# A change to a kernel

A Trainium2 kernel in Tile for eight cores. Each change is traced through the code before it is run; then its result is given, and at the end why.

## The inputs

From the reference program:

~~~python
D_MODEL = 1024
BATCH = 1
SEQ = 1024
DEPTH = 1
MEM_LEN = 256
RET_HEADS = 4
RET_HEAD_DIM = 128
RET_WIDTH = RET_HEADS * RET_HEAD_DIM
DIFF_HEADS = 4
DIFF_HALF_DIM = 64
DIFF_V_DIM = 2 * DIFF_HALF_DIM
DIFF_WIDTH = DIFF_HEADS * DIFF_V_DIM
MIX_WIDTH = RET_WIDTH + DIFF_WIDTH
IN_COLS = 4 * RET_WIDTH + 3 * DIFF_WIDTH
MEM_HEADS = 4
MEM_HEAD_DIM = D_MODEL // MEM_HEADS
D_FF = 2816
CHUNK = 128
Q_BLOCK = 128
EPS = 1e-6
NEG_BIG = -1e30
kernel_name = "hybrid_retention_diffattn_macaron"
_drawn_inputs = setup_float32
def setup_float32(seed: int = 0) -> dict:
    key = jax.random.key(0)
    ks = iter(jax.random.split(key, 40))
    def dense(fan_in, fan_out):
        return jax.random.normal(next(ks), (DEPTH, fan_in, fan_out), jnp.float32) * fan_in ** -0.5
    def gain(n):
        return 1.0 + 0.02 * jax.random.normal(next(ks), (DEPTH, n), jnp.float32)
    def small(n):
        return 0.1 * jax.random.normal(next(ks), (DEPTH, n), jnp.float32)
    return {
        "x": jax.random.normal(next(ks), (BATCH, SEQ, D_MODEL), jnp.float32),
        "mem": jax.random.normal(next(ks), (BATCH, MEM_LEN, D_MODEL), jnp.float32),
        "norm_ffn1": gain(D_MODEL),
        "ffn1_w1": dense(D_MODEL, D_FF),
        "ffn1_w3": dense(D_MODEL, D_FF),
        "ffn1_w2": dense(D_FF, D_MODEL),
        "norm_mix": gain(D_MODEL),
        "w_in": dense(D_MODEL, IN_COLS),
        "ret_norm": gain(RET_HEAD_DIM),
        "diff_q_norm": gain(DIFF_HALF_DIM),
        "diff_k_norm": gain(DIFF_HALF_DIM),
        "lambda_q1": small(DIFF_HALF_DIM),
        "lambda_k1": small(DIFF_HALF_DIM),
        "lambda_q2": small(DIFF_HALF_DIM),
        "lambda_k2": small(DIFF_HALF_DIM),
        "diff_norm": gain(DIFF_V_DIM),
        "w_out": dense(MIX_WIDTH, D_MODEL),
        "norm_mem_q": gain(D_MODEL),
        "norm_mem_kv": gain(D_MODEL),
        "mem_w_q": dense(D_MODEL, D_MODEL),
        "mem_w_kv": dense(D_MODEL, 2 * D_MODEL),
        "mem_q_norm": gain(MEM_HEAD_DIM),
        "mem_k_norm": gain(MEM_HEAD_DIM),
        "mem_w_o": dense(D_MODEL, D_MODEL),
        "norm_ffn2": gain(D_MODEL),
        "ffn2_w1": dense(D_MODEL, D_FF),
        "ffn2_w3": dense(D_MODEL, D_FF),
        "ffn2_w2": dense(D_FF, D_MODEL),
        "norm_out": gain(D_MODEL),
    }
def setup_float32(seed=0):
    import zlib
    import numpy as np
    out = dict(_drawn_inputs(seed))
    spreads = {}
    factors = {'norm_ffn1': 5.005,
     'ret_norm': 7.787,
     'diff_q_norm': 5.885,
     'diff_k_norm': 5.821,
     'lambda_k2': 3.257,
     'diff_norm': 6.088,
     'norm_mem_q': 8.0,
     'norm_mem_kv': 8.0,
     'mem_q_norm': 8.0,
     'mem_k_norm': 8.0,
     'norm_ffn2': 8.0,
     'norm_out': 2.736}
    for name, (base, spread) in spreads.items():
        noise = np.random.default_rng([zlib.crc32(name.encode()), seed]).standard_normal(out[name].shape)
        drawn = base * np.exp(spread * noise) if base else spread * noise
        out[name] = __import__('jax').numpy.asarray(drawn.astype(out[name].dtype))
    for name, factor in factors.items():
        out[name] = (out[name] * factor).astype(out[name].dtype)
    return out
def setup_inputs():
    return {k: jnp.asarray(v).astype(jnp.bfloat16) for k, v in setup_float32(0).items()}
~~~

## The kernel

This version passes the check below. Parts that the changes do not touch are left out, as marked.

~~~python
import numpy as np
import ml_dtypes
import concourse.bass as bass
from concourse import mybir
from concourse.libnrt import ArmIdentity
from concourse.replica_groups import get_dma_mask_from_physical
F32, F16, BF = mybir.dt.float32, mybir.dt.float16, mybir.dt.bfloat16
A, AF, AX = mybir.AluOpType, mybir.ActivationFunctionType, mybir.AxisListType
GROUPS = [list(range(8))]
EPS = 1e-6
def input_shard_spec():
    return {
        "x": (None, "core_a", None),
        "ffn1_w1": (None, None, ("core_b", "hbm")),
        "ffn1_w3": (None, None, ("core_b", "hbm")),
        "ffn1_w2": (None, ("core_b", "hbm"), None),
        "ffn2_w1": (None, None, ("core_b", "hbm")),
        "ffn2_w3": (None, None, ("core_b", "hbm")),
        "ffn2_w2": (None, ("core_b", "hbm"), None),
        "mem_w_kv": (None, None, ("core_a", "core_b", "hbm")),
    }
_ARMS = {ArmIdentity(k, n=128).logical: (k, ArmIdentity(k, n=128).pa) for k in range(128)}
def _target(arm, rank):
    base = arm.logical - arm.logical % 8
    phys, pa = _ARMS[base + rank]
    mask = get_dma_mask_from_physical(_ARMS[arm.logical][0], phys)
    return pa.pnc, pa.rid, mask
def kernel(tc, ins, outs):
# ... lines 29 to 31 left out
    V, S, G, T = nc.vector, nc.scalar, nc.gpsimd, nc.tensor
    def const(name, arr):
        return nc.inline_tensor(np.ascontiguousarray(arr), name=name)
# ... lines 35 to 69 left out
    ):
        def keep(shape, dt, name):
            return kp_.tile(shape, dt, name=name)
        def psum(shape, dt=F32):
            return pp.tile(shape, dt, name="ps", tag="ps")
        def psum2(shape, dt=F32):
            return pb.tile(shape, dt, name="pb", tag="pb")
        def warm(n, rhs):
            p = psum([128, 512])
            for _ in range(n):
                T.matmul(p[:], lhsT=rhs[:, 0:128], rhs=rhs, start=True, stop=True)
        def pow_rs(o, i, w):
            G.tensor_tensor(o, i, mhalf[:, 0:w], op=A.pow)
        mhalf = keep([128, 8], F32, "mhalf")
        V.memset(mhalf[:], -0.5)
        wz = keep([128, 512], BF, "wz")
# ... lines 86 to 91 left out
        xg = fpool.tile([128, 4, 1024], BF, name="xg")
        idf = keep([128, 128], F16, "idf")
        idb = keep([128, 128], BF, "idb")
        def gbc(name, key, eng=nc.sync, pool=None):
            t = (pool or kp_).tile([128, 1024], BF, name="gb_" + name)
            eng.dma_start(out=t[:], in_=ins[key][0:1, :].to_broadcast([128, 1024]))
            return t
        def load_x(t):
            nc.sync.dma_start(out=xg[:, t, :], in_=ins["x"][0, bass.ds((pid + (t + 1)) % 4 * 128, 128), :])
# ... lines 101 to 108 left out
        def load_ffn(which, after=None):
            a = kp_.tile([128, 8, 704], BF, name=f"w1_{which}", tag="w1")
            b = kp_.tile([128, 8, 704], BF, name=f"w3_{which}", tag="w3")
            c = kp_.tile([128, 6, 1024], BF, name=f"w2_{which}", tag="w2")
            if after is not None:
                V.tensor_copy(a[0:1, 0, 0:704:256], after(3))
                V.tensor_copy(b[0:1, 0, 0:704:256], after(3))
                V.tensor_copy(c[0:1, :, 0], after(6))
            ar = ins[f"ffn{which}_w1"][0].rearrange("(k p) f -> p k f", p=128)
            br = ins[f"ffn{which}_w3"][0].rearrange("(k p) f -> p k f", p=128)
            for c0, c1 in ((0, 256), (256, 512), (512, 704)):
                nc.sync.dma_start(out=a[:, :, c0:c1], in_=ar[:, :, c0:c1])
                nc.sync.dma_start(out=b[:, :, c0:c1], in_=br[:, :, c0:c1])
            cr = ins[f"ffn{which}_w2"][0]
            nc.sync.dma_start(out=c[:, 0:5, :], in_=cr[0:640, :].rearrange("(k p) d -> p k d", p=128))
            nc.sync.dma_start(out=c[0:64, 5, :], in_=cr[640:704, :])
            return a, b, c
        W1 = load_ffn(1)
        memt = fpool.tile([128, 2, 1024], BF, name="memt")
# ... lines 128 to 133 left out
        CR = {}
# ... lines 135 to 143 left out
        def wbank(key, c0, after=None):
            t = wbp.tile([128, 8, 512], BF, name="wb", tag="wb")
            if after is not None:
                G.tensor_copy(t[0:1, 0, 0:1], after)
            nc.sync.dma_start(out=t[:], in_=ins[key][0][:, c0:c0 + 512].rearrange("(k p) d -> p k d", p=128))
            return t
        win = {}
# ... lines 151 to 154 left out
        def rms_stat(src_list, name, n=1024):
            ss = keep([128, len(src_list)], F32, name + "_ss")
            for i, s in enumerate(src_list):
                junk = tp.tile([128, 1024], BF, name="junk", tag="junk")
# ... lines 159 to 168 left out
            return r
        def tr8(src, dst, ident, dt, copy):
            p = psum([128, 8, 128], dt)
            for k in range(8):
                T.transpose(p[:, k, :], src[:, k * 128:(k + 1) * 128], ident[:])
            copy(dst, p[:])
        def ffn_alloc(W, pool, y=None):
            a, b, c = W
            ab = pool.tile([128, 8, 128], BF, name="ab")
            G.tensor_copy(ab[:, :, 0:64], a[:, :, 640:704])
            G.tensor_copy(ab[:, :, 64:128], b[:, :, 640:704])
            h = pool.tile([128, 6, 512], F16, name="h")
            y = y or pool.tile([128, 4, 1024], F16, name="y")
            rx = pool.tile([128, 4, 1024], F16, name="rx")
            return ab, h, y, rx
        def ffn_act(h, t, p1, p3, rB, n=128):
            u = tp.tile([128, 512], F32, name="u", tag="u")
            V.tensor_tensor(u[0:n, :], p1, rB[0:n, :], op=A.mult)
            w = tp.tile([128, 512], F32, name="silu", tag="silu")
            S.activation(w[0:n, :], u[0:n, :], AF.Silu)
            V.tensor_tensor(u[0:n, :], w[0:n, :], p3, op=A.mult)
            G.tensor_tensor(h[0:n, t, :], u[0:n, :], rB[0:n, :], op=A.mult)
        def row_scale(p, r):
            T.matmul(p, lhsT=r[:].broadcast_to([128, 128]), rhs=id32[:], start=True, stop=True)
        def ffn_up(W, ab, h, rhs, t, rB):
            a, b, c = W
            if t == 5:
                p1 = psum([128, 512])
                for k in range(8):
                    T.matmul(p1[:], lhsT=ab[:, k, :], rhs=rhs(k), start=k == 0, stop=k == 7)
                ffn_act(h, 5, p1[0:64, :], p1[64:128, :], rB, 64)
                return
            p = psum2([128, 2, 512])
            for i, w in enumerate((a, b)):
                for k in range(8):
                    T.matmul(p[:, i, :], lhsT=w[:, k, t * 128:(t + 1) * 128], rhs=rhs(k), start=k == 0, stop=k == 7)
            ffn_act(h, t, p[:, 0, :], p[:, 1, :], rB)
        def ffn_down(c, h, y, rt, scale):
            for n in range(2):
                p = psum([128, 512])
                for t in range(6):
                    kk = 128 if t < 5 else 64
                    T.matmul(p[:], lhsT=h[0:kk, t, rt * 128:(rt + 1) * 128], rhs=c[0:kk, t, n * 512:(n + 1) * 512], start=t == 0, stop=t == 5)
                if n == 0:
                    S.activation(y[:, rt, 0:512], p[:], AF.Copy, scale=scale)
                else:
                    V.tensor_scalar(y[:, rt, 512:1024], p[:], scale, None, op0=A.mult)
        xT = fpool.tile([128, 8, 512], F16, name="xT")
        p13 = psum2([128, 2, 512])
        y = fpool.tile([128, 4, 1024], F16, name="y")
# ... lines 219 to 227 left out
        rB = fpool.tile([128, 512], F32, name="rB")
# ... lines 229 to 244 left out
        with tc.collective(replica_groups=GROUPS, shared_outs=[rx[:]], sems=1, alternate_barrier_sems=True) as cx:
# ... lines 246 to 251 left out
            for k in range(8):
# ... lines 253 to 256 left out
                T.matmul(px[k // 4][:, k % 4, :], lhsT=xg[:, 3, sl], rhs=idf2[:], start=False, stop=False)
            cx.wait_inc(cx.sems[0], 48, acquire=[rx[:]])
        kvs = keep([128, 1024], F16, "kvs")
        kva = keep([128, 8, 1024], F16, "kva")
        pc = psum([128, 32], BF)
        T.transpose(pc[:, 0:32], crow[:], idb[0:32, 0:32])
        colf = keep([128, 32], F32, "colf")
        V.tensor_copy(colf[:], pc[:])
        def col(key, n=1):
            return colf[:, CR[key]:CR[key] + n]
        gk = keep([128, 2], F32, "gk")
        V.tensor_tensor(gk[:], col("mem_q_norm", 2), col("mem_k_norm", 2), op=A.mult)
        V.tensor_scalar(gk[:], gk[:], 1.0 / 16.0, None, op0=A.mult)
        V.tensor_scalar(gk[:], gk[:], ccs[:, 8:9], ccs[:, 9:10], op0=A.mult, op1=A.add)
        gqk = keep([128, 1], F32, "gqk")
        V.scalar_tensor_tensor(gqk[:], col("diff_q_norm"), 0.125, col("diff_k_norm"), op0=A.mult, op1=A.mult)
        gdn = keep([128, 1], F32, "gdn")
        V.tensor_scalar(gdn[:], col("diff_norm"), 0.8, None, op0=A.mult)
        def kv_norms():
            kvp = psum([128, 4, 128], F16)
            for t in range(2):
                p, rm = pkv[:, t, :], rms[t]
                ss = keep([128, 1], F32, f"kv_ss{t}")
                junk = tp.tile([128, 1024], BF, name="junk", tag="junk")
                S.activation(junk[:, 0:256], p, AF.Square, scale=rm[:, 0:1], accum_out=ss[:])
                V.tensor_scalar(ss[:], ss[:], 1.0 / 256, epst[:, 0:1], op0=A.mult, op1=A.add)
                rk_ = keep([128, 1], F32, f"kv_r{t}")
                pow_rs(rk_[:], ss[:], 1)
                V.tensor_scalar(rk_[:], rk_[:], ccs[:, 8:9], ccs[:, 9:10], op0=A.mult, op1=A.add)
                V.tensor_tensor(rk_[:], rk_[:], rm[:], op=A.mult)
                V.tensor_scalar(kvs[:, t * 256:(t + 1) * 256], p, rk_[:, 0:1], None, op0=A.mult)
                for d in range(2):
                    T.transpose(kvp[:, d * 2 + t, :], kvs[:, t * 256 + d * 128:t * 256 + (d + 1) * 128], idf[:])
            for d in range(2):
                V.tensor_scalar(kvs[:, 512 + d * 256:512 + (d + 1) * 256], kvp[:, 2 * d:2 * d + 2, :].rearrange("p a b -> p (a b)"), gk[:, d:d + 1], None, op0=A.mult)
        def lam_const():
            lp = keep([128, 2, 64], F32, "lp")
            V.tensor_tensor(lp[:], lv[:, 0::2, :], lv[:, 1::2, :], op=A.mult)
            ls = keep([128, 2], F32, "ls")
            V.reduce_sum(ls[:], lp[:], axis=AX.X)
            le = keep([128, 2], F32, "le")
            S.activation(le[:], ls[:], AF.Exp)
            nl = keep([128, 1], F32, "nlam")
            V.tensor_tensor(nl[:], le[:, 1:2], le[:, 0:1], op=A.subtract)
            V.tensor_scalar(nl[:], nl[:], -0.2, None, op0=A.add)
            return nl
        def gcols(key, half):
            c0 = CR[key] + 4 * half
            return colf[:, c0:c0 + 4].unsqueeze(2).broadcast_to([128, 4, 128])
        def col_stat(src, name, eps=EPS, order=(0, 1)):
            sq = tp.tile([128, 8, 128], BF, name="sqT", tag="junk")
            for hf in order:
                S.activation(sq[:, 4 * hf:4 * hf + 4, :], src[hf], AF.Square)
            p = psum([128, 8])
            for i, k in enumerate(k for hf in order for k in range(4 * hf, 4 * hf + 4)):
                T.matmul(p[:, 0:1], lhsT=sq[:, k, :], rhs=onec[:], start=i == 0, stop=i == 7)
            ms = keep([128, 1], F32, name + "_ms")
            V.tensor_scalar(ms[:], p[:, 0:1], 1.0 / 1024, eps, op0=A.mult, op1=A.add)
            r = keep([128, 1], F32, name + "_r")
            pow_rs(r[:], ms[:], 1)
            return r
        x1T = kp_.tile([128, 8, 128], F32, name="x1T", tag="x1")
        xmT = keep([128, 8, 128], F16, "xmT")
# ... lines 320 to 322 left out
        for hf in range(2):
            V.tensor_tensor(xmT[:, 4 * hf:4 * hf + 4, :], px[hf][:], gcols("norm_mix", hf), op=A.mult)
        def proj(lhs, w):
            p = psum([128, 512])
            for k in range(8):
                T.matmul(p[:], lhsT=lhs[:, k, :], rhs=w[:, k, :], start=k == 0, stop=k == 7)
            return p
        r1 = col_stat([px[0][:], px[1][:]], "mix", 4 * EPS, (1, 0))
        for hf in range(2):
            S.activation(x1T[:, 4 * hf:4 * hf + 4, :], px[hf][:], AF.Copy, scale=0.5)
        r1sq = keep([128, 1], F32, "r1sq")
        V.tensor_scalar(r1sq[:], r1[:], r1[:, 0:1], 1.0 / 64, op0=A.mult, op1=A.mult)
        rsc = keep([128, 8], F32, "rsc")
        V.tensor_scalar(rsc[:], ccs[:, 0:8], r1[:, 0:1], None, op0=A.mult)
        for nme, c0 in (("rk", 512), ("rv", 1024), ("rg", 1536)):
            win[nme] = wbank("w_in", c0, rx[0:1, 0, 0:1])
        fa.__exit__(None, None, None)
        ba = tc.sbuf_pool(name="att", bufs=1, reuse_waits="tile")
        ap = ba.__enter__()
        lv = keep([128, 4, 64], BF, "lv")
        for i, key in enumerate(("lambda_q1", "lambda_k1", "lambda_q2", "lambda_k2")):
            nc.sync.dma_start(out=lv[:, i, :], in_=ins[key][0:1, :].to_broadcast([128, 64]))
        par = pid % 2
        mq = keep([128, 256], BF, "mq")
        m01 = keep([128, 256], BF, "m01")
        nc.sync.dma_start(out=mq[:], in_=d_mq[bass.ds(par * 128, 128), :])
        nc.sync.dma_start(out=m01[:], in_=d_m01[bass.ds(par * 128, 128), :])
        sel = keep([128, 32], F16, "sel")
        nc.sync.dma_start(out=sel[:], in_=d_sel[:, :])
        g_out = gbc("out", "norm_out")
        sd = ap.tile([128, 8, 384], F16, name="sd", tag="sd")
        rd = ap.tile([128, 8, 384], F16, name="rd")
        sr = kp_.tile([128, 8, 512], BF, name="sr", tag="w1")
        rr = kp_.tile([128, 8, 512], BF, name="rr", tag="w3")
        p4 = lambda p: p[:].rearrange("p (a b) -> p a b", a=4)
        qk = ap.tile([128, 8, 128], F16, name="qk", tag="qk")
        pqk, r8s, s8s = [], [], []
        for i, nme in enumerate(("dq", "dk")):
            p = proj(xmT, win[nme])
            sq = tp.tile([128, 8, 64], F32, name="sq", tag="silu")
            S.activation(sq[:].rearrange("p a b -> p (a b)"), p[:], AF.Square)
            s8 = keep([128, 8], F32, f"s8_{i}")
            V.reduce_sum(s8[:], sq[:], axis=AX.X)
            V.tensor_scalar(s8[:], s8[:], r1sq[:, 0:1], EPS, op0=A.mult, op1=A.add)
            pqk.append(p)
            s8s.append(s8)
        for i in range(2):
            r8 = keep([128, 8], F32, f"r8_{i}")
            pow_rs(r8[:], s8s[i][:], 8)
            r8s.append(r8)
        for i in range(2):
            r8, p = r8s[i], pqk[i]
            V.tensor_scalar(r8[:], r8[:], r1[:, 0:1], None, op0=A.mult)
            V.tensor_tensor(qk[:, 4 * i:4 * i + 4, :].rearrange("p h (m d) -> p (h m) d", m=2), p[:].rearrange("p (a b) -> p a b", a=8), r8[:].unsqueeze(2).broadcast_to([128, 8, 64]), op=A.mult)
        p = proj(xmT, win["dv"])
        for m in range(2):
            S.activation(sd[:, m::2, 256:384], p4(p), AF.Copy, scale=r1[:, 0:1])
        p = proj(xmT, win["rq"])
        qr = ap.tile([128, 4, 128], BF, name="qr")
        V.tensor_tensor(qr[:], p4(p), rsc[:, 0:4].unsqueeze(2).broadcast_to([128, 4, 128]), op=A.mult)
        pt = [psum([128, 4, 128], F16) for _ in range(2)]
        for k in range(8):
            T.transpose(pt[k // 4][:, k % 4, :], qk[:, k, :], idf[:])
        for m in range(2):
            S.activation(sd[:, m::2, 0:128], pt[0][:], AF.Copy, scale=gqk[:, 0:1])
            V.tensor_copy(sd[:, m::2, 128:256], pt[1][:])
        p = proj(xmT, win["rk"])
        kr = ap.tile([128, 4, 128], BF, name="kr")
        V.tensor_tensor(kr[:], p4(p), rsc[:, 4:8].unsqueeze(2).broadcast_to([128, 4, 128]), op=A.mult)
        with tc.collective(replica_groups=GROUPS, shared_outs=[rd[:], rr[:]], sems=2) as cx:
            i0 = cx.remote_dma_broadcast_einops(rd[:], sd[:], remote_sem=cx.sems[0], rearrange="R p S f -> S p R f")
            p = proj(xmT, win["rv"])
            for m in range(2):
                S.activation(sr[:, m::2, 384:512], p4(p), AF.Copy, scale=r1[:, 0:1])
            pt = [psum([128, 4, 128], BF) for _ in range(2)]
            for i, src in enumerate((qr, kr)):
                for k in range(4):
                    T.transpose(pt[i][:, k, :], src[:, k, :], idb[:])
            for m in range(2):
                S.copy(sr[:, m::2, 0:128], pt[0][:])
                V.tensor_copy(sr[:, m::2, 128:256], pt[1][:])
                G.tensor_copy(sr[:, m::2, 256:384], kr[:])
            i1 = cx.remote_dma_broadcast_einops(rr[:], sr[:], remote_sem=cx.sems[1], rearrange="R p S f -> S p R f")
            cx.wait_inc(cx.sems[0], i0, acquire=[rd[:]])
            cx.wait_inc(cx.sems[1], i1, acquire=[rr[:]])
        p = proj(xmT, win["rg"])
        sg = ap.tile([128, 512], F16, name="sg")
        S.activation(sg[:], p[:], AF.Silu, scale=r1[:, 0:1])
        sgT = ap.tile([128, 4, 128], F16, name="sgT")
        pt = psum([128, 4, 128], F16)
        for k in range(4):
            T.transpose(pt[:, k, :], sg[:, k * 128:(k + 1) * 128], idf[:])
        S.copy(sgT[:], pt[:])
        wkv = kp_.tile([128, 8, 256], BF, name="wkv", tag="w2")
        nc.sync.dma_start(out=wkv[:], in_=ins["mem_w_kv"][0].rearrange("(k p) d -> p k d", p=128))
        kvT = ap.tile([128, 2, 8, 128], F16, name="kvT", tag="aT")
        for t in range(2):
            tr8(kvg[:, t, :], kvT[:, t], idf, F16, V.tensor_copy)
        pkv = psum([128, 2, 256])
        for t in range(2):
            for k in range(8):
                T.matmul(pkv[:, t, :], lhsT=kvT[:, t, k, :], rhs=wkv[:, k, :], start=k == 0, stop=k == 7)
        epst = keep([128, 1], F32, "epst")
        V.tensor_copy(epst[:], rd[:, 0, 0:1])
        V.memset(epst[:], EPS)
        kv_norms()
        nlam = lam_const()
        gt = rr[0:1, 0, 0:1]
        wout = [wbank("w_out", 0, gt), wbank("w_out", 512, gt)]
        wq = [wbank("mem_w_q", 0, gt), wbank("mem_w_q", 512, gt)]
        KA = [ap.tile([66, 1024], F16, name=f"KA{a}", tag=f"KA{a}") for a in range(2)]
        QA = [ap.tile([66, 512], F16, name=f"QA{a}") for a in range(2)]
        for a in range(2):
            G.memset(QA[a][64:66, :], 1.0)
            nc.scalar.dma_start(out=KA[a][64:66, :], in_=d_aug[bass.ds(pid * 2, 2), :])
        for a in range(2):
            V.tensor_copy(KA[a][0:64, :].rearrange("p (r q) -> p r q", r=8), rd[64 * a:64 * a + 64, :, 128:256])
            src = rd[64 * a:64 * a + 64, :, 0:128].rearrange("p (s m) q -> p s m q", m=2)
            V.tensor_copy(QA[a][0:64, :].rearrange("p (s m q) -> p s m q", s=4, m=1), src[:, :, bass.ds(par, 1), :])
        odT = ap.tile([128, 4, 128], F16, name="odT")
        orT = ap.tile([128, 4, 128], F16, name="orT")
        rdo = ap.tile([128, 4, 128], F16, name="rdo")
        rro = ap.tile([128, 4, 128], F16, name="rro")
        def scores(s):
            w = 256 * (s + 1)
            P = ap.tile([128, 2, w], F16, name="P", tag=("P0", "P1", "P2", "sd")[s])
            nm = keep([128, 2], F32, f"nm{s}")
            l = keep([128, 2], F32, f"l{s}")
            for a in range(2):
                p = psum2([128, 1024]) if s >= 2 else psum([128, 512])
                for c0 in range(0, w, 512):
                    c1 = min(w, c0 + 512)
                    T.matmul(p[:, c0:c1], lhsT=QA[a][:, s * 128:(s + 1) * 128], rhs=KA[a][:, c0:c1], start=True, stop=c1 < w)
                T.matmul(p[:, w - 256:w], lhsT=idb[:], rhs=mq[:], start=False, stop=True)
                V.reduce_max(nm[:, a:a + 1], p[:, 0:w], axis=AX.X, negate=True)
                S.activation(P[:, a, 0:w], p[:, 0:w], AF.Exp, bias=nm[:, a:a + 1], accum_out=l[:, a:a + 1])
            return P, l
        def combine(s):
            P, l = a[s]
            w = 256 * (s + 1)
            nb = 2 * (s + 1)
            rl = keep([128, 2], F32, f"rl{s}")
            V.reciprocal(rl[:], l[:])
            cf = keep([128, 1], F32, f"cf{s}")
            V.scalar_tensor_tensor(cf[:], rl[:, 1:2], nlam[:, 0:1], l[:, 0:1], op0=A.mult, op1=A.mult)
            V.scalar_tensor_tensor(P[:, 0, 0:w], P[:, 1, 0:w], cf[:, 0:1], P[:, 0, 0:w], op0=A.mult, op1=A.add)
            pt = psum2([128, 8, 128], F16)
            for b in range(nb):
                T.transpose(pt[:, b, :], P[:, 0, b * 128:(b + 1) * 128], idf[:])
            aT = ap.tile([128, 8, 128], F16, name="aT", tag="aT" if s == 3 else f"aT{s % 2}")
            (S.copy if s % 2 else V.tensor_copy)(aT[:, 0:nb, :], pt[:, 0:nb, :])
            a[s] = aT, rl
        def values(s):
            aT, rl = a[s]
            nb = 2 * (s + 1)
            p = psum([128, 128])
            for b in range(nb):
                T.matmul(p[:], lhsT=aT[:, b, :], rhs=rd[:, b, 256:384], start=b == 0, stop=b == nb - 1)
            ss = keep([128, 1], F32, f"o_ss{s}")
            junk = tp.tile([128, 1024], BF, name="junk", tag="junk")
            S.activation(junk[:, 0:128], p[:], AF.Square, scale=rl[:, 0:1], accum_out=ss[:])
            V.tensor_scalar(ss[:], ss[:], 1.0 / 128, EPS, op0=A.mult, op1=A.add)
            dr = keep([128, 1], F32, f"o_r{s}")
            pow_rs(dr[:], ss[:], 1)
            on = ap.tile([128, 128], F16, name="on", tag=f"on{s}")
            V.tensor_scalar(on[:], p[:], dr[:, 0:1], rl[:, 0:1], op0=A.mult, op1=A.mult)
            a[s] = on
        def turn(s):
            pt2 = psum([128, 128], F16)
            T.transpose(pt2[:], a[s][:], idf[:])
            S.activation(odT[:, s, :], pt2[:], AF.Copy, scale=gdn[:, 0:1])
        ron = ap.tile([128, 4, 128], F16, name="ron")
        rqs = ap.tile([128, 4, 128], BF, name="rqs")
        st = ap.tile([128, 3, 128], BF, name="st")
        sc = ap.tile([128, 4, 2, 128], BF, name="sc", tag="sc")
        def ret_scores():
            src = rr[:, :, 0:128].rearrange("p (s m) q -> p s m q", m=2)
            V.tensor_copy(rqs[:].unsqueeze(2), src[:, :, bass.ds(par, 1), :])
            pS = psum([128, 3, 128])
            for s in range(1, 4):
                for m in range(2 * s):
                    T.matmul(pS[:, s - 1, :], lhsT=rr[:, m, 256:384], rhs=rr[:, m, 384:512], start=m == 0, stop=m == 2 * s - 1)
            S.copy(st[:], pS[:])
            for hf in range(2):
                p = psum([128, 2, 256])
                for s in range(2):
                    for b in range(2):
                        T.matmul(p[:, s, b * 128:(b + 1) * 128], lhsT=rr[:, 4 * hf + 2 * s + b, 128:256], rhs=rqs[:, 2 * hf + s, :], start=True, stop=True)
                V.tensor_tensor(sc[:, 2 * hf:2 * hf + 2].rearrange("p s b q -> p s (b q)"), p[:], m01[:].unsqueeze(1).broadcast_to([128, 2, 256]), op=A.mult)
        def ret_values():
            pO = psum([128, 4, 128])
            for s in range(4):
                for b in range(2):
                    T.matmul(pO[:, s, :], lhsT=sc[:, s, b, :], rhs=rr[:, 2 * s + b, 384:512], start=b == 0, stop=s == 0 and b == 1)
                if s:
                    T.matmul(pO[:, s, :], lhsT=rqs[:, s, :], rhs=st[:, s - 1, :], start=False, stop=True)
            bs = keep([128, 4, 6], F32, "bs")
            mv = keep([128, 4, 2], F32, "mv")
            for s in range(4):
                V.bn_stats(bs[:, s, :], pO[:, s, :])
                V.bn_aggr(mv[:, s, :], bs[:, s, :])
            gv = keep([128, 4], F32, "gv")
            V.tensor_scalar(gv[:], mv[:, :, 1], EPS, None, op0=A.add)
            gr = keep([128, 4], F32, "gr")
            pow_rs(gr[:], gv[:], 4)
            nmr = keep([128, 4], F32, "nmr")
            V.scalar_tensor_tensor(nmr[:], mv[:, :, 0], -1.0, gr[:], op0=A.mult, op1=A.mult)
            for s in range(4):
                S.activation(ron[:, s, :], pO[:, s, :], AF.Identity, scale=gr[:, s:s + 1], bias=nmr[:, s:s + 1])
        def ret_turn():
            pt = psum([128, 4, 128], F16)
            for s in range(4):
                T.transpose(pt[:, s, :], ron[:, s, :], idf[:])
            S.activation(orT[:], pt[:], AF.Copy, scale=col("ret_norm"))
        def owners(t):
            return sum(bin(_target(arm_, t)[2]).count("1") for arm_ in (ArmIdentity(q, n=128) for q in range(128)) if arm_.logical // 8 == 0 and arm_.logical % 2 == t % 2)
        assert all(owners(t) == 48 for t in range(8))
        G.tensor_copy(kva[0:1, 0, 0:1], gt)
        with tc.collective(replica_groups=GROUPS, shared_outs=[rdo[:], rro[:], kva[:]], sems=3, alternate_barrier_sems=True) as cx:
            def to_owner(dst, src, ss, sem):
                for arm in tc.SwitchCoreId([mybir.EngineType.Pool], n=128):
                    r = arm.logical % 8
                    for s in ss:
                        pnc, rid, mask = _target(arm, 2 * s + r % 2)
                        cx.remote_dma(dst[:, r // 2, :], src[:, s, :], remote_sem=sem, pid=pnc, routing_id=rid, dma_engine_mask=mask)
            kinc = cx.remote_dma_broadcast_einops(kva[:], kvs[:], remote_sem=cx.sems[2], repeat="R p f -> S p R f")
            a = {3: scores(3), 2: scores(2)}
            ret_scores()
            a[1] = scores(1)
            combine(3)
            ret_values()
            a[0] = scores(0)
            combine(2)
            values(3)
            combine(1)
            ret_turn()
            values(2)
            combine(0)
            turn(3)
            values(1)
            turn(2)
            values(0)
            to_owner(rro, orT, range(4), cx.sems[0])
            turn(1)
            turn(0)
            warm(4, orT[:].rearrange("p a b -> p (a b)"))
            to_owner(rdo, odT, range(4), cx.sems[1])
            cx.wait_inc(cx.sems[0], 48, acquire=[rro[:]])
            cx.wait_inc(cx.sems[2], kinc, acquire=[kva[:]])
            cx.wait_inc(cx.sems[1], 48, acquire=[rdo[:]])
        wo = [wbank("mem_w_o", 0, rdo[0:1, 0, 0:1]), wbank("mem_w_o", 512, rdo[0:1, 0, 0:1])]
        W2 = load_ffn(2, lambda n: rdo[0:1, 0, 0:n])
        def projT(w, rhs, k0=0, k1=8):
            ps = []
            for hf in range(2):
                p = psum([128, 4, 128])
                for c in range(4):
                    for k in range(k0, k1):
                        T.matmul(p[:, c, :], lhsT=w[hf][:, k, c * 128:(c + 1) * 128], rhs=rhs(k), start=k == k0, stop=k == k1 - 1)
                ps.append(p)
            return ps
        rg_ = ap.tile([128, 4, 128], F16, name="rgT")
        V.tensor_tensor(rg_[:], rro[:], sgT[:], op=A.mult)
        x1r = ap.tile([128, 8, 128], F32, name="x1r", tag="sr")
        ps = projT(wout, lambda k: rg_[:, k, :], 0, 4)
        for hf in range(2):
            V.tensor_tensor(x1r[:, 4 * hf:4 * hf + 4, :], ps[hf][:], x1T[:, 4 * hf:4 * hf + 4, :], op=A.add)
        x2T = ap.tile([128, 8, 128], F32, name="x2T", tag="sd")
        xqT = ap.tile([128, 8, 128], F16, name="xqT", tag="KA0")
        ps = projT(wout, lambda k: rdo[:, k - 4, :], 4, 8)
        for hf in range(2):
            sl = slice(4 * hf, 4 * hf + 4)
            V.tensor_tensor(x2T[:, sl, :], ps[hf][:], x1r[:, sl, :], op=A.add)
            V.tensor_tensor(xqT[:, sl, :], x2T[:, sl, :], gcols("norm_mem_q", hf), op=A.mult)
        r2 = col_stat([x2T[:, 0:4, :], x2T[:, 4:8, :]], "mq")
        q2T = ap.tile([128, 8, 128], F16, name="q2T", tag="KA1")
        sq2 = ap.tile([128, 8, 128], BF, name="sq2", tag="qk")
        ps = projT(wq, lambda k: xqT[:, k, :])
        for hf in range(2):
            sl = slice(4 * hf, 4 * hf + 4)
            V.tensor_copy(q2T[:, sl, :], ps[hf][:])
            S.activation(sq2[:, sl, :], ps[hf][:], AF.Square)
        pq = psum([128, 4])
        for h in range(4):
            for d in range(2):
                T.matmul(pq[:, h:h + 1], lhsT=sq2[:, 2 * h + d, :], rhs=onec[:], start=d == 0, stop=d == 1)
        r2q = keep([128, 1], F32, "r2q")
        V.tensor_scalar(r2q[:], r2[:], r2[:, 0:1], 1.0 / 256, op0=A.mult, op1=A.mult)
        qs = keep([128, 4], F32, "qs")
        V.tensor_scalar(qs[:], pq[:], r2q[:, 0:1], EPS, op0=A.mult, op1=A.add)
        qrs = keep([128, 4], F32, "qrs")
        pow_rs(qrs[:], qs[:], 4)
        V.tensor_scalar(qrs[:], qrs[:], r2[:, 0:1], None, op0=A.mult)
        warm(4, q2T[:, 0:4, :].rearrange("p a b -> p (a b)"))
        Pm = ap.tile([128, 4, 256], F16, name="Pm", tag="P2")
        Pn = ap.tile([128, 4, 256], F16, name="Pn", tag="P1")
        nb = keep([128, 4], F32, "nb")
        l4 = keep([128, 4], F32, "l4")
        pm = psum2([128, 4, 256])
        for h in range(4):
            for d in range(2):
                T.matmul(pm[:, h, :], lhsT=q2T[:, 2 * h + d, :], rhs=kva[:, h, 512 + d * 256:512 + (d + 1) * 256], start=d == 0, stop=d == 1)
        for hf in range(2):
            V.reduce_max(nb[:, 2 * hf:2 * hf + 2], pm[:, 2 * hf:2 * hf + 2, :], axis=AX.X, negate=True)
        V.tensor_tensor(nb[:], nb[:], qrs[:], op=A.mult)
        PmT = ap.tile([128, 8, 128], F16, name="PmT", tag="aT")
        oT = ap.tile([128, 8, 128], F16, name="oT", tag="aT0")
        pt = psum([128, 8, 128], F16)
        for h in range(4):
            S.activation(Pm[:, h, :], pm[:, h, :], AF.Exp, scale=qrs[:, h:h + 1], bias=nb[:, h:h + 1], accum_out=l4[:, h:h + 1])
            V.reciprocal(l4[:, h:h + 1], l4[:, h:h + 1])
            V.tensor_scalar(Pn[:, h, :], Pm[:, h, :], l4[:, h:h + 1], None, op0=A.mult)
# ... lines 635 to 638 left out
        for hh in range(2):
            p = psum([128, 4, 128])
            for h in range(2 * hh, 2 * hh + 2):
                for d in range(2):
# ... lines 643 to 645 left out
        x3T = kp_.tile([128, 8, 128], F32, name="x3T", tag="x1")
        xs = ap.tile([128, 8, 128], F16, name="xs", tag="sc")
        rBo = ap.tile([128, 128], F32, name="rBo")
        xTg = keep([128, 4, 8, 128], F16, "xTg")
        rBg = keep([128, 4, 128], F32, "rBg")
        ps = projT(wo, lambda k: oT[:, k, :])
        with tc.collective(replica_groups=GROUPS, shared_outs=[xTg[:], rBg[:]], sems=2, alternate_barrier_sems=True) as cx:
            def to_mates(dst, src, sem):
                for arm in tc.SwitchCoreId([mybir.EngineType.Pool], n=128):
                    r = arm.logical % 8
                    for j in range(4):
                        pnc, rid, mask = _target(arm, r - r % 4 + j)
                        cx.remote_dma(dst(r % 4), src, remote_sem=sem, pid=pnc, routing_id=rid, dma_engine_mask=mask)
            for hf in range(2):
                sl = slice(4 * hf, 4 * hf + 4)
                V.tensor_tensor(x3T[:, sl, :], ps[hf][:], x2T[:, sl, :], op=A.add)
                V.tensor_tensor(xs[:, sl, :], x3T[:, sl, :], gcols("norm_ffn2", hf), op=A.mult)
            to_mates(lambda j: xTg[:, j], xs[:], cx.sems[0])
            r3 = col_stat([x3T[:, 0:4, :], x3T[:, 4:8, :]], "f2")
            warm(6, xs[:, 4:8, :].rearrange("p a b -> p (a b)"))
            prb = psum([128, 128])
            row_scale(prb[:], r3)
            S.copy(rBo[:], prb[:])
            to_mates(lambda j: rBg[:, j, :], rBo[:], cx.sems[1])
            cx.wait_inc(cx.sems[0], 64, acquire=[xTg[:]])
            cx.wait_inc(cx.sems[1], 64, acquire=[rBg[:]])
        ba.__exit__(None, None, None)
        fb = tc.sbuf_pool(name="ffn2", bufs=1, reuse_waits="tile")
        fp2 = fb.__enter__()
        ab, h, y, rx = ffn_alloc(W2, fp2)
        gb = [fp2.tile([128, 4, 1024], BF, name=f"gb{g}") for g in range(2)]
        x3r = fp2.tile([32, 4, 1024], F16, name="x3r")
        for t in range(6):
            ffn_up(W2, ab, h, lambda k: xTg[:, :, k, :], t, rBg[:].rearrange("p j q -> p (j q)"))
        for g in gb:
            for rt in range(4):
                G.memset(g[:, rt, :], 0.0)
        x3f = fp2.tile([128, 8, 128], F16, name="x3f", tag="x3T")
        x3h = fp2.tile([128, 1024], F16, name="x3h")
        G.tensor_copy(x3f[:], x3T[:])
        p = psum([128, 8, 128], F16)
        for k in range(8):
            T.transpose(p[:, k, :], x3f[:, k, :], idf[:])
        V.tensor_copy(x3h[:], p[:].rearrange("p a b -> p (a b)"))
        W2d = W2[2]
        with tc.collective(replica_groups=GROUPS, shared_outs=[rx[:], x3r[:], gb[0][:], gb[1][:]], sems=9, alternate_barrier_sems=True) as cx:
            def to_group(dst, src, sem):
                for arm in tc.SwitchCoreId([mybir.EngineType.Pool], n=128):
                    r = arm.logical % 8
                    for j in range(4):
                        pnc, rid, mask = _target(arm, r - r % 4 + j)
                        cx.remote_dma(dst(r % 4), src(j), remote_sem=sem, pid=pnc, routing_id=rid, dma_engine_mask=mask)
            def finish(rt):
                ps = []
                ss = keep([32, 2], F32, f"fo_ss{rt}")
                for n in range(2):
                    sl = slice(n * 512, (n + 1) * 512)
                    p = psum([128, 512])
                    T.matmul(p[0:32, :], lhsT=idf[0:32, 0:32], rhs=x3r[:, rt, sl], start=True, stop=False)
                    T.matmul(p[0:32, :], lhsT=sel[:], rhs=rx[:, rt, sl], start=False, stop=True)
                    junk = tp.tile([128, 1024], BF, name="junk", tag="junk")
                    S.activation(junk[0:32, 0:512], p[0:32, :], AF.Square, accum_out=ss[:, n:n + 1])
                    ps.append(p)
                ms = keep([32, 1], F32, f"fo_ms{rt}")
                V.tensor_tensor(ms[:], ss[:, 0:1], ss[:, 1:2], op=A.add)
                V.tensor_scalar(ms[:], ms[:], 1.0 / 1024, EPS, op0=A.mult, op1=A.add)
                r4 = keep([32, 1], F32, f"fo_r{rt}")
                G.tensor_tensor(r4[:], ms[:], mhalf[0:32, 0:1], op=A.pow)
                yo = tp.tile([32, 1024], BF, name="yo", tag="xn")
# ... lines 715 to 717 left out
                return yo
            def gather(rt, yo):
                for arm in tc.SwitchCoreId([mybir.EngineType.Pool], n=128):
                    r = arm.logical % 8
                    pnc, rid, mask = _target(arm, 0)
                    j = r % 4
                    cx.remote_dma(gb[r // 4][32 * j:32 * j + 32, rt, :], yo[:], remote_sem=cx.sems[4 + rt], pid=pnc, routing_id=rid, dma_engine_mask=mask)
            def collect(rt):
                for arm in tc.SwitchCoreId([mybir.EngineType.Pool], n=128):
                    if arm.logical % 8 == 0:
                        tot = sum(bin(get_dma_mask_from_physical(_ARMS[arm.logical + q][0], _ARMS[arm.logical][0])).count("1") for q in range(8))
                        cx.wait_inc(cx.sems[4 + rt], tot, acquire=[gb[0][:, rt, :], gb[1][:, rt, :]])
                for g in range(2):
                    nc.sync.dma_start(out=out[0, 512 * g + 128 * rt:512 * g + 128 * rt + 128, :], in_=gb[g][:, rt, :])
            to_group(lambda i: x3r[:, i, :], lambda j: x3h[32 * j:32 * j + 32, :], cx.sems[8])
            yos = {}
            for rt in range(4):
                ffn_down(W2d, h, y, rt, 0.5)
                to_group(lambda i: rx[32 * i:32 * i + 32, rt, :], lambda j: y[32 * j:32 * j + 32, rt, :], cx.sems[rt])
                if rt == 0:
                    cx.wait_inc(cx.sems[8], 64, acquire=[x3r[:]])
                if rt >= 2:
                    gather(rt - 2, yos[rt - 2])
                cx.wait_inc(cx.sems[rt], 64, acquire=[rx[:, rt, :]])
                if rt >= 1:
                    yos[rt - 1] = finish(rt - 1)
# ... lines 744 to 753 left out
~~~

## The check

Each version is built for the chip and then run in the instruction-level simulator with its race detector on. The run must end, and the outputs must be finite and agree with the reference within bounds. A version can fail by a data race, a semaphore race, a deadlock, NaN or inf, wrong values, a read of memory that it has not written, or a refusal by the build. The simulator fills memory that was never written with NaN and refuses most reads of bytes that still belong to an earlier tile. Tile gives a tile its slot at its first write; tiles of one tag take their slots in the order in which the code first writes them, while other ready work may be reordered; a deadlock over slots is found when the kernel is built. The race detector takes semaphore waits and drains, with what follows from them, as order. Queue order serves between TensorE's matmuls and transposes, except in the row-tile case below; on another engine it does not order a compute instruction's write after an earlier compute instruction's read, whatever the distance. It also counts as data races, when nothing orders them, two engines on one PSUM bank and 32-partition quadrant, reads included; two matmuls from different row tiles of one tiling mode into one bank and quadrant; and two Pool instructions in which different Q7 cores both read or both write the same 16 partitions, the cores being counted from each operand's start partition. A wait on an engine's compute instruction covers its earlier compute instructions. Most reads of SBUF or PSUM bytes last written under another tensor's name are refused, padding included.

## Change 1, to the kernel above

~~~diff
--- before.py
+++ after.py
@@ -284,11 +284,11 @@
                 pow_rs(rk_[:], ss[:], 1)
                 V.tensor_scalar(rk_[:], rk_[:], ccs[:, 8:9], ccs[:, 9:10], op0=A.mult, op1=A.add)
                 V.tensor_tensor(rk_[:], rk_[:], rm[:], op=A.mult)
-                V.tensor_scalar(kvs[:, t * 256:(t + 1) * 256], p, rk_[:, 0:1], None, op0=A.mult)
+                S.activation(kvs[:, t * 256:(t + 1) * 256], p, AF.Copy, scale=rk_[:, 0:1])
                 for d in range(2):
                     T.transpose(kvp[:, d * 2 + t, :], kvs[:, t * 256 + d * 128:t * 256 + (d + 1) * 128], idf[:])
             for d in range(2):
-                V.tensor_scalar(kvs[:, 512 + d * 256:512 + (d + 1) * 256], kvp[:, 2 * d:2 * d + 2, :].rearrange("p a b -> p (a b)"), gk[:, d:d + 1], None, op0=A.mult)
+                S.activation(kvs[:, 512 + d * 256:512 + (d + 1) * 256], kvp[:, 2 * d:2 * d + 2, :].rearrange("p a b -> p (a b)"), AF.Copy, scale=gk[:, d:d + 1])
         def lam_const():
             lp = keep([128, 2, 64], F32, "lp")
             V.tensor_tensor(lp[:], lv[:, 0::2, :], lv[:, 1::2, :], op=A.mult)
@@ -356,7 +356,7 @@
         rr = kp_.tile([128, 8, 512], BF, name="rr", tag="w3")
         p4 = lambda p: p[:].rearrange("p (a b) -> p a b", a=4)
         qk = ap.tile([128, 8, 128], F16, name="qk", tag="qk")
-        pqk, r8s, s8s = [], [], []
+        pqk, s8s = [], []
         for i, nme in enumerate(("dq", "dk")):
             p = proj(xmT, win[nme])
             sq = tp.tile([128, 8, 64], F32, name="sq", tag="silu")
@@ -366,29 +366,27 @@
             V.tensor_scalar(s8[:], s8[:], r1sq[:, 0:1], EPS, op0=A.mult, op1=A.add)
             pqk.append(p)
             s8s.append(s8)
+        r8 = keep([128, 2, 8], F32, "r8")
         for i in range(2):
-            r8 = keep([128, 8], F32, f"r8_{i}")
-            pow_rs(r8[:], s8s[i][:], 8)
-            r8s.append(r8)
+            pow_rs(r8[:, i, :], s8s[i][:], 8)
+        V.tensor_scalar(r8[:], r8[:], r1[:, 0:1], None, op0=A.mult)
         for i in range(2):
-            r8, p = r8s[i], pqk[i]
-            V.tensor_scalar(r8[:], r8[:], r1[:, 0:1], None, op0=A.mult)
-            V.tensor_tensor(qk[:, 4 * i:4 * i + 4, :].rearrange("p h (m d) -> p (h m) d", m=2), p[:].rearrange("p (a b) -> p a b", a=8), r8[:].unsqueeze(2).broadcast_to([128, 8, 64]), op=A.mult)
+            V.tensor_tensor(qk[:, 4 * i:4 * i + 4, :].rearrange("p h (m d) -> p (h m) d", m=2), pqk[i][:].rearrange("p (a b) -> p a b", a=8), r8[:, i, :].unsqueeze(2).broadcast_to([128, 8, 64]), op=A.mult)
         p = proj(xmT, win["dv"])
         for m in range(2):
             S.activation(sd[:, m::2, 256:384], p4(p), AF.Copy, scale=r1[:, 0:1])
         p = proj(xmT, win["rq"])
         qr = ap.tile([128, 4, 128], BF, name="qr")
         V.tensor_tensor(qr[:], p4(p), rsc[:, 0:4].unsqueeze(2).broadcast_to([128, 4, 128]), op=A.mult)
+        p = proj(xmT, win["rk"])
+        kr = ap.tile([128, 4, 128], BF, name="kr")
+        V.tensor_tensor(kr[:], p4(p), rsc[:, 4:8].unsqueeze(2).broadcast_to([128, 4, 128]), op=A.mult)
         pt = [psum([128, 4, 128], F16) for _ in range(2)]
         for k in range(8):
             T.transpose(pt[k // 4][:, k % 4, :], qk[:, k, :], idf[:])
         for m in range(2):
             S.activation(sd[:, m::2, 0:128], pt[0][:], AF.Copy, scale=gqk[:, 0:1])
             V.tensor_copy(sd[:, m::2, 128:256], pt[1][:])
-        p = proj(xmT, win["rk"])
-        kr = ap.tile([128, 4, 128], BF, name="kr")
-        V.tensor_tensor(kr[:], p4(p), rsc[:, 4:8].unsqueeze(2).broadcast_to([128, 4, 128]), op=A.mult)
         with tc.collective(replica_groups=GROUPS, shared_outs=[rd[:], rr[:]], sems=2) as cx:
             i0 = cx.remote_dma_broadcast_einops(rd[:], sd[:], remote_sem=cx.sems[0], rearrange="R p S f -> S p R f")
             p = proj(xmT, win["rv"])
@@ -422,10 +420,6 @@
         for t in range(2):
             for k in range(8):
                 T.matmul(pkv[:, t, :], lhsT=kvT[:, t, k, :], rhs=wkv[:, k, :], start=k == 0, stop=k == 7)
-        epst = keep([128, 1], F32, "epst")
-        V.tensor_copy(epst[:], rd[:, 0, 0:1])
-        V.memset(epst[:], EPS)
-        kv_norms()
         nlam = lam_const()
         gt = rr[0:1, 0, 0:1]
         wout = [wbank("w_out", 0, gt), wbank("w_out", 512, gt)]
@@ -436,9 +430,9 @@
             G.memset(QA[a][64:66, :], 1.0)
             nc.scalar.dma_start(out=KA[a][64:66, :], in_=d_aug[bass.ds(pid * 2, 2), :])
         for a in range(2):
-            V.tensor_copy(KA[a][0:64, :].rearrange("p (r q) -> p r q", r=8), rd[64 * a:64 * a + 64, :, 128:256])
+            (S.copy if a else V.tensor_copy)(KA[a][0:64, :].rearrange("p (r q) -> p r q", r=8), rd[64 * a:64 * a + 64, :, 128:256])
             src = rd[64 * a:64 * a + 64, :, 0:128].rearrange("p (s m) q -> p s m q", m=2)
-            V.tensor_copy(QA[a][0:64, :].rearrange("p (s m q) -> p s m q", s=4, m=1), src[:, :, bass.ds(par, 1), :])
+            (S.copy if a else V.tensor_copy)(QA[a][0:64, :].rearrange("p (s m q) -> p s m q", s=4, m=1), src[:, :, bass.ds(par, 1), :])
         odT = ap.tile([128, 4, 128], F16, name="odT")
         orT = ap.tile([128, 4, 128], F16, name="orT")
         rdo = ap.tile([128, 4, 128], F16, name="rdo")
@@ -457,7 +451,7 @@
                 V.reduce_max(nm[:, a:a + 1], p[:, 0:w], axis=AX.X, negate=True)
                 S.activation(P[:, a, 0:w], p[:, 0:w], AF.Exp, bias=nm[:, a:a + 1], accum_out=l[:, a:a + 1])
             return P, l
-        def combine(s):
+        def combine(s, E):
             P, l = a[s]
             w = 256 * (s + 1)
             nb = 2 * (s + 1)
@@ -465,7 +459,7 @@
             V.reciprocal(rl[:], l[:])
             cf = keep([128, 1], F32, f"cf{s}")
             V.scalar_tensor_tensor(cf[:], rl[:, 1:2], nlam[:, 0:1], l[:, 0:1], op0=A.mult, op1=A.mult)
-            V.scalar_tensor_tensor(P[:, 0, 0:w], P[:, 1, 0:w], cf[:, 0:1], P[:, 0, 0:w], op0=A.mult, op1=A.add)
+            E.scalar_tensor_tensor(P[:, 0, 0:w], P[:, 1, 0:w], cf[:, 0:1], P[:, 0, 0:w], op0=A.mult, op1=A.add)
             pt = psum2([128, 8, 128], F16)
             for b in range(nb):
                 T.transpose(pt[:, b, :], P[:, 0, b * 128:(b + 1) * 128], idf[:])
@@ -537,7 +531,6 @@
         def owners(t):
             return sum(bin(_target(arm_, t)[2]).count("1") for arm_ in (ArmIdentity(q, n=128) for q in range(128)) if arm_.logical // 8 == 0 and arm_.logical % 2 == t % 2)
         assert all(owners(t) == 48 for t in range(8))
-        G.tensor_copy(kva[0:1, 0, 0:1], gt)
         with tc.collective(replica_groups=GROUPS, shared_outs=[rdo[:], rro[:], kva[:]], sems=3, alternate_barrier_sems=True) as cx:
             def to_owner(dst, src, ss, sem):
                 for arm in tc.SwitchCoreId([mybir.EngineType.Pool], n=128):
@@ -545,41 +538,43 @@
                     for s in ss:
                         pnc, rid, mask = _target(arm, 2 * s + r % 2)
                         cx.remote_dma(dst[:, r // 2, :], src[:, s, :], remote_sem=sem, pid=pnc, routing_id=rid, dma_engine_mask=mask)
-            kinc = cx.remote_dma_broadcast_einops(kva[:], kvs[:], remote_sem=cx.sems[2], repeat="R p f -> S p R f")
             a = {3: scores(3), 2: scores(2)}
             ret_scores()
             a[1] = scores(1)
-            combine(3)
+            combine(3, V)
             ret_values()
             a[0] = scores(0)
-            combine(2)
+            combine(2, G)
             values(3)
-            combine(1)
+            combine(1, V)
             ret_turn()
             values(2)
-            combine(0)
+            combine(0, V)
             turn(3)
             values(1)
+            values(0)
             turn(2)
-            values(0)
             to_owner(rro, orT, range(4), cx.sems[0])
             turn(1)
             turn(0)
-            warm(4, orT[:].rearrange("p a b -> p (a b)"))
             to_owner(rdo, odT, range(4), cx.sems[1])
+            epst = keep([128, 1], F32, "epst")
+            V.tensor_copy(epst[:], odT[:, 1, 0:1])
+            V.memset(epst[:], EPS)
+            kv_norms()
+            kinc = cx.remote_dma_broadcast_einops(kva[:], kvs[:], remote_sem=cx.sems[2], repeat="R p f -> S p R f")
             cx.wait_inc(cx.sems[0], 48, acquire=[rro[:]])
+            cx.wait_inc(cx.sems[1], 48, acquire=[rdo[:]])
             cx.wait_inc(cx.sems[2], kinc, acquire=[kva[:]])
-            cx.wait_inc(cx.sems[1], 48, acquire=[rdo[:]])
         wo = [wbank("mem_w_o", 0, rdo[0:1, 0, 0:1]), wbank("mem_w_o", 512, rdo[0:1, 0, 0:1])]
         W2 = load_ffn(2, lambda n: rdo[0:1, 0, 0:n])
         def projT(w, rhs, k0=0, k1=8):
-            ps = []
-            for hf in range(2):
-                p = psum([128, 4, 128])
-                for c in range(4):
-                    for k in range(k0, k1):
-                        T.matmul(p[:, c, :], lhsT=w[hf][:, k, c * 128:(c + 1) * 128], rhs=rhs(k), start=k == k0, stop=k == k1 - 1)
-                ps.append(p)
+            ps = [psum([128, 4, 128]) for _ in range(2)]
+            for q0 in range(k0, k1, 4):
+                for hf in range(2):
+                    for c in range(4):
+                        for k in range(q0, q0 + 4):
+                            T.matmul(ps[hf][:, c, :], lhsT=w[hf][:, k, c * 128:(c + 1) * 128], rhs=rhs(k), start=k == k0 and c == 0, stop=k == k1 - 1 and c == 3)
             return ps
         rg_ = ap.tile([128, 4, 128], F16, name="rgT")
         V.tensor_tensor(rg_[:], rro[:], sgT[:], op=A.mult)
@@ -613,7 +608,6 @@
         qrs = keep([128, 4], F32, "qrs")
         pow_rs(qrs[:], qs[:], 4)
         V.tensor_scalar(qrs[:], qrs[:], r2[:, 0:1], None, op0=A.mult)
-        warm(4, q2T[:, 0:4, :].rearrange("p a b -> p (a b)"))
         Pm = ap.tile([128, 4, 256], F16, name="Pm", tag="P2")
         Pn = ap.tile([128, 4, 256], F16, name="Pn", tag="P1")
         nb = keep([128, 4], F32, "nb")
@@ -679,7 +673,7 @@
             ffn_up(W2, ab, h, lambda k: xTg[:, :, k, :], t, rBg[:].rearrange("p j q -> p (j q)"))
         for g in gb:
             for rt in range(4):
-                G.memset(g[:, rt, :], 0.0)
+                S.copy(g[:, rt, :].rearrange("p (a b) -> p a b", a=2), wz[:].unsqueeze(1).broadcast_to([128, 2, 512]))
         x3f = fp2.tile([128, 8, 128], F16, name="x3f", tag="x3T")
         x3h = fp2.tile([128, 1024], F16, name="x3h")
         G.tensor_copy(x3f[:], x3T[:])
~~~

### Trace

1. The diff, in order.
 - `kv_norms`: two `V.tensor_scalar` become `S.activation(..., AF.Copy, scale=...)`, reading `pkv` and `kvp` (PSUM) and writing `kvs`.
 - `r8`: two [128,8] tiles become one [128,2,8], with one scaling for both halves.
 - The `rk` projection and `kr` move ahead of the `qk` transposes (tag `ps`).
 - The `epst` lines and `kv_norms()` leave the spot after `pkv`.
 - `KA[1]` and `QA[1]` are copied by `S.copy`.
 - `combine(s, E)`: s=2 uses Pool.
 - `G.tensor_copy(kva[0:1, 0, 0:1], gt)` goes; the `kva` broadcast moves behind `to_owner(rdo, ...)`; `values(0)` passes `turn(2)`; two `warm` calls go.
 - The waits on `sems[1]` and `sems[2]` swap.
 - `projT`: loop order and start/stop flags.
 - `gb` zeroing: `S.copy` from `wz` instead of `G.memset`.

2. `kv_norms` on ScalarE. ACT may read PSUM at any dtype. `p` is F32 [128,256], and `kvp[:, 2*d:2*d+2, :]` is F16 [128,256] flattened. The destination `kvs` is SBUF F16. The scales `rk_[:, 0:1]` and `gk[:, d:d+1]` are [128,1] F32, the form already used in `S.activation(sd[...], AF.Copy, scale=gqk[:, 0:1])`. Columns: t=0 fills 0:256, t=1 256:512, d=0 512:768, d=1 768:1024. All 1024 are written before the broadcast. Arithmetic is the same product.

3. `r8`. Does `pow_rs` fit? `o` is `r8[:, i, :]` [128,8], `mhalf[:, 0:8]` [128,8], `s8s[i]` [128,8]. Both Pool instructions write partitions starting at 0, so each core keeps its own 16. The following scaling reads all 16 columns, i=0 filling 0:8 and i=1 filling 8:16. `r8[:, i, :].unsqueeze(2)` gives [128,8,1], broadcast to 64. The removed list `r8s` has no other printed use.

4. `rk` earlier. `p = proj(xmT, win["rk"])` takes one `ps` slot, drained by the `kr` multiply, which needs only `rsc`. The two `pt` tiles follow and drain into `sd`. `kr` is still written before `G.tensor_copy(sr[...], kr[:])`. Names are rebound only after use.

5. `pkv` now lives from its matmuls to `kv_norms()` at the end of the collective. Can the `ps` slots deadlock? The pool sizes are left out. Eight banks exist; `pb` slots span two banks, and `projT` takes two `ps` tiles, as does `pt = [psum(...), psum(...)]`. Slots come from a free pool, so an older live tile does not block a ring position. While `pkv` holds one bank, the demands are: `scores(1)` one tile per a, each drained by `reduce_max` and `Exp`; `pS` drained by `S.copy(st...)`; two `p` drained into `sc`; `pO` drained into `ron`; `values` p drained into `on`; `pt2` drained into `odT`. None of these drains needs a later `ps` tile, so a single other slot suffices. `kvp` then needs one besides `pkv`. The first `projT` pair comes after `pkv` is drained. Progress holds with as few as two slots.

6. `epst`. `V.tensor_copy(epst[:], odT[:, 1, 0:1])` reads what `turn(1)` wrote; then `V.memset(epst[:], EPS)`. The two V writes are tracked by Tile as a WAW. Does anything read `epst` earlier? In printed code only `kv_norms` does, and its only call follows. Lines of `rms_stat` and `finish` are left out, but `rms_stat` is used before the old definition existed. `rms`, `gk`, `pkv` are set earlier and not rebound in printed code.

7. `KA`/`QA` on ScalarE. For a=1 the source is `rd[64:128, ...]` and the destination `KA[1][0:64, :]`: start partitions 64 and 0, 64 rows each, SBUF both sides. `bass.ds(par, 1)` needs the register value on ACT; `nc.scalar.dma_start(... d_aug[bass.ds(pid * 2, 2), :])` already uses `pid` there, and `par = pid % 2` is an expression on it. Shapes are [64,4,1,128] both sides. Rows 64:66 stay with the memset and the DMA.

8. `combine(2, G)`. P[:, 0], P[:, 1] are SBUF F16 [128,768], `cf2` SBUF [128,1]. Pool touches no PSUM here. All operands start at partition 0, so core k reads and writes 16k to 16k+15 only. In place, the output equals the second input element by element. The transposes after it depend on Pool's completion through Tile. Pool neighbours: `pow_rs` calls, also starting at partition 0. The Trainium skill does not list `scalar_tensor_tensor` among Pool's operations, which leaves a small doubt about the build; Pool does run `tensor_tensor` on SBUF and the operands break no stated rule.

9. `kva`. With its local write gone, who orders the incoming data? `kva` is a `keep` tile of its own name, and nothing printed reads or writes it before. Its bytes are first written by the broadcast, like `rdo`, `rro` and `xTg`, which have no local write either. It stays in `shared_outs`, and `cx.wait_inc(cx.sems[2], kinc, acquire=[kva[:]])` precedes the `pm` matmuls. `kinc` is now assigned before that wait. `sems[2]` has one kind of increment, `sems[0]` and `sems[1]` still expect 48 each.
 Can cores block one another? Each core's sends precede all its waits, and `kvs` depends only on local work. So no cycle.

10. Reordering `values(0)` and `turn(2)`: `a[2]` is `on2` from `values(2)`, and `a[0]` is the pair from `combine(0)`. `turn(0)` follows `values(0)`. Tag `aT0` is written by s=2 then s=0, and `values(2)` has read it before. Removing the `warm` calls removes only an unread PSUM tile.

11. `projT`. Each hf has one bank, [128,4,128] F32 = 2 KiB. Suspicion: only c=0, k=k0 has start, so are columns of c=1..3 accumulated on stale data? The start matmul covers M=128, thus all four quadrants, and clears the bits of the whole bank. c=0: k=0 overwrites, k=1..3 add. c=1, k=0: bits clear, overwrites. c=3 likewise. Second trip q0=4: every column's bit is set, k=4..7 add. Last: c=3, k=7 stops. No second start intervenes, so no bits are lost, which the old inner order would not have allowed with a per-c start across q0. For k0=4, k1=8 one trip runs, start at k=4, c=0.
 Could another column overtake the start? No: c=1, k=0 writes the same bank of the same tile as c=0, k=0, where Tile gives two TensorE instructions queue order as written, and matmuls complete in program order. The range steps give 4 or 8 k values, both multiples of 4. Consumers read `ps[hf]` after the last write; Tile tracks the bank.

12. `gb`. The source is `wz` BF [128,512] broadcast to [128,2,512], the destination [128,1024] viewed alike: every byte is covered. Line 86, which should fill `wz`, is left out; by name and shape it is a zero tile, and the fill is not guessed beyond that. The copy precedes the collective that lists `gb` in `shared_outs`, so the order with remote writes is as for the memset.

13. Weighing: no certain fault found. The riskiest new access is the start-less first matmul of c=1..3 in `projT`, closed by `start=k == k0 and c == 0` clearing the whole bank. Next is the long-held `pkv`, closed by drains that need no later `ps` tile. Residual doubts are the Pool `scalar_tensor_tensor`, the hidden pool sizes and the `wz` fill. The forecast is a pass.

Verdict before the run: it passes the check (chance of passing: 77 in 100).

### Result

The version was refused by the build.

~~~text
ValueError: I-1409: Engine Pool is invalid for TensorScalarPtr instruction. Must be DVE. A scalar_tensor_tensor runs only on the Vector engine (DVE), and the compiler refuses the program. Use nc.vector.scalar_tensor_tensor
~~~

## Trying a fix

Step 8 raised this doubt about the build: `combine(2, G)` makes `E.scalar_tensor_tensor` a Pool instruction, the `TensorScalarPtr` of I-1409, which must run on DVE. The operands are not at fault. Passing `V` supplies the engine required; no other printed `scalar_tensor_tensor` is on Pool, and the rest stays.

~~~diff
--- before.py
+++ after.py
@@ -545,5 +545,5 @@
             ret_values()
             a[0] = scores(0)
-            combine(2, G)
+            combine(2, V)
             values(3)
             combine(1, V)
~~~

With `V` the four combines issue the instruction that the passing kernel already used, on the same operands, so the refusal goes. The patch adds no tile and no new arithmetic. The risk is a fault that the refusal hid: the long-held `pkv` with pool sizes left out, the removed `kva` write before the collective, or the `wz` fill. Steps 5 and 9 argue against the main ones, so a pass is likely. Chance of passing: 79 in 100.

The patched version passed the check.

The run confirms that the engine was the ground for refusal and that the rest of change 1 passes the check (the patched version was not run on a chip). The patch cures the fault. It gives up the planned move of the s=2 combination to Pool; `E` stays and is now always `V`. No other printed place needs mending.

## Why change 1 failed

The rule that decides the case is the build's: a `scalar_tensor_tensor` runs only on the Vector engine, whatever its operands. It comes from the message. Before the change the line read `V.scalar_tensor_tensor` for every s, and that alone kept it legal; the new parameter `E` let a caller choose another engine.

On a chip. The build refuses this version, so no program exists and nothing reaches a chip.

The trace in hindsight. Step 8 went wrong. It had the right line and noted "a small doubt about the build", then set it aside because "Pool does run `tensor_tensor` on SBUF and the operands break no stated rule". It took one elementwise form being legal on Pool as support for another. Step 13 repeated the doubt as a residual one and ranked it below risks that had already been closed.

The kernel before the change gave a hint: every printed `scalar_tensor_tensor` in it (`gqk`, `cf`, `P`, `nmr`) is on `V`, while the printed compute instructions given to Pool are `tensor_tensor`, `tensor_copy` and `memset`. That is a hint and not a proof; the engine restriction itself is a build rule.

Step 9's "Each core's sends precede all its waits" was not the deciding ground: by default `cx.wait_inc` holds no engine by itself, and this core's later users of the acquired buffers wait. The same step's "`kvs` depends only on local work" is false: `kv_norms` reads `epst`, whose first write reads `odT`, and `odT` is computed from `rd`, which the peers fill. The broadcast that fills `rd` belongs to the earlier collective, so still no cycle follows.

Step 5's list of demands on the `ps` slots is incomplete: `scores(0)` takes `ps` tiles as `scores(1)` does, and `ret_turn` takes one, which is drained into `orT`. Neither drain needs a later `ps` tile, so the step's conclusion is not changed.

The patched version keeps the rest of the change, so the check found no fault in the lines that steps 2 to 7 and 9 to 12 cleared.

To carry over. When a change moves an instruction to another engine, check that this very instruction is allowed there, not a similar one: Pool takes `tensor_tensor` on SBUF, but the build refuses `scalar_tensor_tensor` on it.
